# Hybrid attention layer with a feed-forward network using seven block products

A Trainium2 kernel in Tile, and a series of changes to it. Each change is traced through the code, then its result is given.

The kernel computes windowed and forgetting attention with meta tokens, a mixing projection, and a gated feed-forward network over 1024 rows of width 1024. In the mixing projection and the feed-forward network each float32 operand is split into a high and a low float32r part, and three matmuls per pair of operand tiles accumulate in PSUM. The gate and up matrices are multiplied in 22 blocks of seven Winograd-style products. For the first blocks the products "11" and "12" are issued ahead, between the transposes, and the partial sums of the blocks in `SNAP` are copied out of PSUM. Semaphores and slot waits are generated from tracked accesses, while `pe`, `act`, `dve` and `pool` are pinned to program order after `pinned.update(PINB)`, so a slot must be freed by work that does not stand behind its next writer.

## The inputs

The reference program's inputs, by name, type and shape:

~~~text
x: float32 [1, 1024, 1024]
meta_tokens: float32 [16, 1024]
rel_bias: float32 [32, 8]
ln_pre_mix: float32 [1, 1024]
ln_post_mix: float32 [1, 1024]
ln_pre_ffn: float32 [1, 1024]
ln_post_ffn: float32 [1, 1024]
w_in: float32 [1, 1024, 2312]
b_forget: float32 [1, 8]
sinks: float32 [1, 8]
w_out: float32 [1, 1024, 1024]
w_gate_up: float32 [1, 1024, 5632]
w_down: float32 [1, 2816, 1024]
~~~

## The kernel

This version passes the check below. Parts that the changes do not touch are left out, as marked.

~~~python
import itertools
import math
from collections import deque
from contextlib import ExitStack
import numpy as np
import concourse.bass as bass
import concourse.tile as tile
from concourse import mybir
from concourse.masks import make_identity
from concourse._compat import with_exitstack
F32 = mybir.dt.float32
F32R = mybir.dt.float32r
AF = mybir.ActivationFunctionType
ALU = mybir.AluOpType
AX = mybir.AxisListType
PSUM = bass.MemoryType.PSUM
DRAM = bass.MemoryType.DRAM
P = 128
D = 1024
SEQ = 1024
NM = 16
L = SEQ + NM
HD = 64
NK = D // P
NT = SEQ // P
DFF = 2816
NF = DFF // P
NP = NF // 2
HALF = 512
EPS = 1e-6
NEG = -1e30
N_BUCKETS = 32
MAX_DISTANCE = 128
SEL_LO = 64
SEL_ROWS = SEL_LO + N_BUCKETS + 1
WV = 383
W0 = 271
VL = WV + W0 + NM
VROW = VL + 2
BW = 272
WSLOT = 144
PE_NS = 0.423
TR_NS = 109.0
FILL_FIRST = 0.0
FILL_RATE0 = 0.0
FILL_WINDOW = 1.3
FILL_FORGET = 1.2
FILL_LAST = 2.0
AHEAD = 0.65
LAT_P = 4000.0
LAT_W = 7000.0
LAT_O = 1900.0
LAT_T = 2500.0
PINB = {"pe", "act", "dve", "pool"}
Q_HI_AT = 3
Q_LO_AT = 5
TICK = (1500, 0, 1500, 1500, 3000, 2500, 3000, 1500)
TICK_LAST = 1500.0
BIAS_AT = 5
N_EARLY = 2
PAD_LEFT = 72
PAD_RIGHT = 24
CHUNKS = ((0, 272), (272, 384), (656, 384))
# ... lines 64 to 80 left out
def raw_ap(t, offset, dims):
    return bass.AP(tensor=t.tensor, offset=t.offset + offset, ap=[list(d) for d in dims])
@with_exitstack
def hymba_kernel(ctx, tc, x, meta, rel_bias, g_pre_mix, g_post_mix, g_pre_ffn, g_post_ffn,
# ... lines 85 to 88 left out
        def __init__(self, eng, name):
            self.eng, self.name = eng, name
        def __getattr__(self, op):
            fn = getattr(self.eng, op)
            def call(*a, **k):
                i = fn(*a, **k)
                if self.name in pinned:
                    tc.keep_in_program_order(i)
                return i
# ... lines 98 to 100 left out
    def open_pool(name, side, **kw):
        st = ExitStack()
        p = st.enter_context(tc.tile_pool(name=name, bufs=1, side=side, reuse_waits="tile", **kw))
        return p, st
    def f(ap):
        return ap.bitcast(F32)
    def split(src, hi, lo, hi_src=None):
        act.copy(hi, src if hi_src is None else hi_src)
        dve.tensor_tensor(lo, src, f(hi), op=ALU.subtract)
    def split_weights(src, hi, lo, n=1, lo_eng=None):
        m = src.shape[1] // n
        for i in range(n):
            c = slice(i * m, (i + 1) * m)
            pool.tensor_scalar(hi[:, c], src[:, c], 1.0, 1.0, op0=ALU.mult, op1=ALU.mult)
            (lo_eng or dve).tensor_tensor(lo[:, c], src[:, c], f(hi[:, c]), op=ALU.subtract)
    dram = ctx.enter_context(tc.tile_pool(name="dram", bufs=1, space=DRAM))
    cp = ctx.enter_context(tc.tile_pool(name="consts", bufs=1, side="left"))
    ws = ctx.enter_context(tc.tile_pool(name="wstage", bufs=1, side="right"))
    def raw_tile(name, shape=(P, NK, P)):
        return ws.tile(list(shape), F32, name=name, tag="raw", bufs=3)
    mhalf = cp.tile([P, 1], F32, name="mhalf")
    pool.memset(mhalf, -0.5)
    nsink = cp.tile([P, 8], F32, name="nsink")
    bfb = cp.tile([P, 8], F32, name="bfb")
    pool.memset(cp.tile([P, PAD_LEFT], F32, name="pad_left"), 0.0)
    mix71 = cp.tile([P, 2, 512], F32R, name="mix71")
    ident = cp.tile([P, P], F32, name="ident")
    make_identity(nc, ident)
    bias_dram = dram.tile([8, P, VROW], F32, name="bias_dram")
    cum_dram = dram.tile([8, L], F32, name="cum_dram")
    mix_dram = dram.tile([D, SEQ], F32, name="mix_dram")
    h1_dram = dram.tile([SEQ, D], F32, name="h1_dram")
    act_dram = {n: [dram.tile([P, HALF], F32, name=f"act{n}_{i}") for i in range(NP)] for n in ("11", "12", "22", "1", "2", "3", "4")}
    down_dram = {n: [dram.tile([P, HALF], F32, name=f"down{n}_{i}") for i in range(NP)] for n in ("1", "2", "3", "4")}
    def rstd_of(ss, pl, name):
        v = pl.tile([P, 1], F32, name=name + "v", tag="rsv", bufs=4)
        r = pl.tile([P, 1], F32, name=name + "r", tag="rsr", bufs=4)
        pool.tensor_scalar(v, ss, 1.0 / D, EPS, op0=ALU.mult, op1=ALU.add)
        pool.tensor_tensor(r, v, mhalf, op=ALU.pow)
        return r
    hnp, hn_st = open_pool("hn", "right")
    hnh = hnp.tile([P, NK, L], F32R, name="hnh")
    hnl = hnp.tile([P, NK, L], F32R, name="hnl")
    pool.memset(hnp.tile([P, NM], F32, name="pad_hn"), 0.0)
    ap_, att_st = open_pool("att", "left")
    va = ap_.tile([P, NT, 2, P], F32R, name="va", tag="v", bufs=2)
    qs_of = {0: [ap_.tile([P, SEQ], F32R, name=f"qsa0{e}", tag="qs", bufs=4) for e in "eo"]}
    kda = [ap_.tile([P, NT, WSLOT], F32R, name=f"kda{g}", tag="kd", bufs=3) for g in range(2)]
    kla = [ap_.tile([P, NT, WSLOT], F32R, name=f"kla{g}", tag="kl", bufs=4) for g in range(2)]
    ptm = [ap_.tile([P, 512], F32R, name=f"ptm{i}") for i in range(2)]
    vmt = [ap_.tile([P, 2, P], F32R, name=f"vm{i}") for i in range(3)]
# ... lines 152 to 154 left out
    psA_pool = psA.enter_context(tc.tile_pool(name="psA", bufs=1, space=PSUM, reuse_waits="tile"))
    def ps(tag, name, shape=(P, 512)):
        tag, n = {"S": ("X", 5), "T": ("X", 5), "O": ("O", 1), "G": ("G", 2)}[tag]
        return psA_pool.tile(list(shape), F32, name=name, tag=tag, bufs=n)
# ... lines 159 to 162 left out
    def load_in(later=False):
# ... lines 164 to 166 left out
        if c0 == 640:
            both = ap_.tile([P, 2, NK, P], F32R, name="wva", tag="v", bufs=2)
            hi, lo = both[:, 0], both[:, 1]
        else:
            hi = ws.tile([P, NK, WSLOT], F32R, name=f"wih{c0}", tag="whl", bufs=4)[:, :, :P]
            lo = ws.tile([P, NK, WSLOT], F32R, name=f"wil{c0}", tag="whl", bufs=4)[:, :, :P]
        w_ready.append((hi, lo))
        if later:
            return (lambda: pool.tensor_scalar(hi, raw, 1.0, 1.0, op0=ALU.mult, op1=ALU.mult),
                    lambda eng: eng.tensor_tensor(lo, raw, f(hi), op=ALU.subtract))
        split_weights(raw, hi, lo, 1, pool)
    def take_w(c0):
        i = w_order.index(c0)
        while len(w_ready) < min(i + 2, len(w_order)):
            load_in()
        return w_ready[i]
    xt_of = {}
    def load_x(t, pl, tag, bufs=3):
        xt_of[t] = pl.tile([P, D], F32, name=f"xt{t}", tag=tag, bufs=bufs)
        sp.dma_start(xt_of[t][:NM] if t < 0 else xt_of[t], meta if t < 0 else x[0, t * P:(t + 1) * P, :])
    grow = ap_.tile([1, D], F32, name="grow", tag="P", bufs=4)
# ... lines 188 to 197 left out
    sel = ap_.tile([N_BUCKETS + 1, VL], F32, name="sel", tag="kd", bufs=3)
    sp.dma_start(sel, selector)
    tabx = ap_.tile([SEL_ROWS, 8], F32, name="tabx")
# ... lines 201 to 207 left out
    pool.memset(ws.tile([P, PAD_RIGHT], F32, name="pad_right", tag="pad", bufs=1), 0.0)
    pinned.update(("pe", "act", "dve", "pool"))
    gpre = ap_.tile([P, D], F32, name="gpre", tag="cum", bufs=2)
    ones = ap_.tile([1, P], F32, name="ones", tag="tmp", bufs=1)
# ... lines 212 to 217 left out
    selr = ap_.tile([SEL_ROWS, VL], F32R, name="selr", tag="cum", bufs=2)
    tabr = ap_.tile([SEL_ROWS, 8], F32R, name="tabr")
    def split_bias():
        pool.memset(f(selr[N_BUCKETS:SEL_LO]), 0.0)
        for r in (0, SEL_LO):
            pool.tensor_scalar(selr[r:r + N_BUCKETS + 1], sel, 1.0, 1.0, op0=ALU.mult, op1=ALU.mult)
        dve.tensor_scalar(tabr, tabx, 1.0, None, op0=ALU.mult)
        dve.tensor_tensor(tabr[SEL_LO:], tabx[SEL_LO:], f(tabr[SEL_LO:]), op=ALU.subtract)
    def bias_vector(h, engines):
        vec = ap_.tile([P, VROW], F32, name=f"vec{h}", tag="qs", bufs=4)
# ... lines 228 to 233 left out
    def norm_sums(t):
        n, xt = NM if t < 0 else P, xt_of[t]
        hn = ap_.tile([P, D], F32, name=f"hn{t}", tag="P", bufs=4)
        ss = ap_.tile([P, 1], F32, name=f"ss{t}", tag="ss", bufs=4)
        act.activation(hn[:n], xt[:n], AF.Square, accum_out=ss[:n])
        v = ap_.tile([P, 1], F32, name=f"nv{t}", tag="rsv", bufs=4)
        r = ap_.tile([P, 1], F32, name=f"nr{t}", tag="rsr", bufs=4)
# ... lines 241 to 243 left out
    def norm_scale(t):
        n, (hn, r) = NM if t < 0 else P, hn_of[t]
        dve.scalar_tensor_tensor(hn[:n], xt_of[t][:n], r[:n], gpre[:n], op0=ALU.mult, op1=ALU.mult)
# ... lines 247 to 257 left out
    def flush():
        while deferred:
            deferred.pop(0)()
# ... lines 261 to 269 left out
    def q_tiles(name):
        return [ap_.tile([P, SEQ], F32R, name=f"qs{name}{e}", tag="qs", bufs=4) for e in "eo"]
    def q_chunk(w, qs, c, name):
# ... lines 273 to 275 left out
        for e in range(2):
            h, l = slice(e * 64, e * 64 + 64), slice(64 - e * 64, 128 - e * 64)
            act.mul(qs[e][h, cs], g[h], 0.125)
            dve.scalar_tensor_tensor(qs[e][l, cs], g[h], 0.125, f(qs[e][h, cs]), op0=ALU.mult, op1=ALU.subtract)
    def v_chunk(w, vt, vm, i, name):
        c0, n = CHUNKS[i]
        g = ps("G", f"pv{name}{i}")
        yield from project(g[:, :n], w, c0, n)
        st = ap_.tile([P, 384], F32, name=f"vst{name}{i}", tag="vst", bufs=1)
        act.copy(st[:, :n], g[:, :n])
        def transposes():
            off = 0
            if i == 0:
                tp = ps("T", f"vtm{name}")
                pe.transpose(tp[0:NM, 0:P], st[:, 0:NM], ident)
                src = tp[0:NM, 0:P].rearrange("t (h d) -> t h d", h=2)
                for r in (0, 32):
                    act.copy(vm[r:r + NM, :, 0:64], src)
                    dve.tensor_tensor(vm[r:r + NM, :, 64:128], src, f(vm[0:NM, :, 0:64]), op=ALU.subtract)
                off = NM
            nt = (n - off) // P
            t0 = (c0 + off - NM) // P
            tp = ps("T", f"vtp{name}{i}", (P, 4, P))
            for j in range(nt):
                pe.transpose(tp[:, j, :], st[:, off + j * P:off + (j + 1) * P], ident)
            src = tp[:, 0:nt, :].rearrange("t j (h d) -> t j h d", h=2)
            split(src, vt[:, t0:t0 + nt, :, 0:64], vt[:, t0:t0 + nt, :, 64:128])
        deferred.append(transposes)
    vma = vmt[0]
    def ka_chunk(w, i):
# ... lines 306 to 308 left out
        for e in range(2):
# ... lines 310 to 312 left out
            if i == 0:
                m = g[h, 0:NM].unsqueeze(1).broadcast_to([64, NT, NM])
                act.copy(kda[e][h, :, 0:NM], m)
                dve.tensor_tensor(kla[e][h, :, 0:NM], m, f(kda[e][h, :, 0:NM]), op=ALU.subtract)
                off = NM
            nt = (n - off) // P
# ... lines 319 to 324 left out
    def run(g):
        for _ in g:
            pass
    ready_tiles = [0]
    def first_chunks():
        for i, tiles in enumerate((1, 4, 7)):
            yield tiles
            if i < 2:
# ... lines 333 to 351 left out
    def warm_up(n):
        w = ps("S", f"warm{len(warm)}", (P, 4, P))
        warm.append(w)
        for i in range(n):
            pe.transpose(w[:, i % 4, :], ident, ident)
    def late_bias():
        for h in range(8):
            bias_vector(h, (dve.tensor_copy, act.copy))
# ... lines 360 to 399 left out
    wf_raw = ap_.tile([P, NK, 8], F32, name="wf_raw", tag="P", bufs=4)
    sp.dma_start(wf_raw, w_in[0, :, 2304:2312].rearrange("(k p) c -> p k c", p=P))
    wf = ap_.tile([P, NK, 16], F32R, name="wf")
    act.copy(wf[:, :, 0:8], wf_raw)
    dve.tensor_tensor(wf[:, :, 8:16], wf_raw, f(wf[:, :, 0:8]), op=ALU.subtract)
    advance(7, 1e9)
    pinned.difference_update(("act", "dve", "pool"))
# ... lines 407 to 423 left out
    def enqueue(label, g):
        queue.append((label, g, []))
    def fill():
        while credit[0] > 0:
            if not fill_step():
                credit[0] = 0.0
    def need(label):
        while label not in done:
            if not fill_step():
                assert label in done, label
# ... lines 434 to 440 left out
    def fill_gates():
        fT = ap_.tile([16, L], F32, name="fT", tag="cum", bufs=2)
# ... lines 443 to 452 left out
    def fill_gates2():
        fT = gate["fT"]
        z, e1, w1, w2 = [ap_.tile([P, 9, 8], F32, name=f"fz{i}", tag=f"fz{i}", bufs=1) for i in range(4)]
# ... lines 456 to 482 left out
    def fill_gates3():
        a1 = gate["a1"]
        spT = ap_.tile([8, L], F32, name="spT", tag="cum", bufs=2)
        for i, ts_ in enumerate(((0, 1, 2, 3), (4, 5, 6, 7), (8,))):
            tp = ps("T", f"stp{i}")
            c0, w = None, 0
# ... lines 489 to 499 left out
    def fill_v():
        wv = take_w(1792)
        vt, vm = ap_.tile([P, NT, 2, P], F32R, name="vb0", tag="v", bufs=2), vmt[1]
        early_v.extend([vt, vm])
        for i in range(3):
            yield from v_chunk(wv, vt, vm, i, "b0")
    def fill_pair(p):
        if p == 0:
            vt, vm = early_v
        else:
            wv = take_w(1792 + p * P)
            vt = ap_.tile([P, NT, 2, P], F32R, name=f"vb{p}", tag="v", bufs=2)
# ... lines 512 to 520 left out
        kl = [ap_.tile([P, L], F32R, name=f"klb{p}{e}", tag="kl", bufs=4) for e in range(2)]
        kd = [ap_.tile([P, L], F32R, name=f"kdb{p}{e}", tag="kd", bufs=3) for e in range(2)]
        yield "att1" if p == 0 else f"att{p + 3}e"
        for i in range(3):
# ... lines 525 to 528 left out
            for e in range(2):
                h, o = slice(e * 64, e * 64 + 64), slice(64 - e * 64, 128 - e * 64)
                act.copy(kd[e][h, cs], g[h, :n])
                dve.tensor_tensor(kl[e][h, cs], g[h, :n], f(kd[e][h, cs]), op=ALU.subtract)
                if i == 2:
                    sp.dma_start(f(kd[e][o]), f(kd[e][h]))
# ... lines 535 to 538 left out
    def o_out(o, cols, half_shape, mix, mcols, e, name):
        h, l = slice(e * 64, e * 64 + 64), slice(64 - e * 64, 128 - e * 64)
        tmp = ap_.tile([P] + half_shape, F32, name=f"ot{name}", tag="tmp", bufs=1)
        act.copy(tmp[h], cols(o, l))
        dve.tensor_tensor(mcols(mix, h), cols(o, h), tmp[h], op=ALU.add)
    def load_bias(c):
        bt = ap_.tile([P, 2, BW + WSLOT], F32, name=f"bt{c}", tag="cum", bufs=2)
# ... lines 546 to 554 left out
        def __init__(self, cost, emit, after, gives=None, latency=0.0, before=None):
            self.cost, self.emit, self.gives, self.latency = cost, emit, gives, latency
            self.reads = after, before
        def ready(self):
            return max(ready_at.get(k, 0) for k in self.reads) <= clock[0]
    pm_i = [0]
    bias_of = {}
    def next_pm():
        pm_i[0] += 1
        return ptm[pm_i[0] % 2]
    class Window:
        def __init__(self, c, u):
            self.c, self.u = c, u
            self.label = f"q{c}"
        def rate(self):
            return FILL_WINDOW
        def prepare(self):
            if self.u == 0:
                bias_of[self.c] = load_bias(self.c)
        def scores(self):
# ... lines 575 to 578 left out
            self.p = pt_ = ap_.tile([P, 4, BW], F32, name=f"P{c}{u}", tag="P", bufs=4)
            mx, ls, nm, es = [ap_.tile([P, 2, 2], F32, name=f"{x}{c}{u}", tag=x, bufs=4) for x in ("mx", "ls", "nm", "es")]
            nsb = nsink[:, 2 * c:2 * c + 2].unsqueeze(1).broadcast_to([P, 2, 2])
            def row(j, e):
# ... lines 583 to 597 left out
                if e == 1 and j == 1:
                    dve.tensor_tensor(es, nm, nsb, op=ALU.subtract)
                    act.activation(es, es, AF.Exp)
                    dve.tensor_tensor(ls, ls, es, op=ALU.add)
# ... lines 602 to 608 left out
        def outputs(self):
# ... lines 610 to 614 left out
            def t_meta():
# ... lines 616 to 619 left out
                act.copy(pm[0:NM], tm)
                dve.tensor_tensor(pm[32:32 + NM], tm, f(pm[0:NM]), op=ALU.subtract)
            def t_win(w):
                r0 = 2 if (u == 0 and w == 0) else 0
# ... lines 624 to 626 left out
                pts[w] = ap_.tile([P, 2, 512], F32R, name=f"PT{c}{u}{w}", tag="PT", bufs=3)
                split(tp[:, r0:, :].rearrange("p a b -> p (a b)"), pts[w][:, 0, r0 * P:], pts[w][:, 1, r0 * P:])
            def pv_meta():
                ref["o"] = ps("O", f"o{c}{u}")
                pe.matmul(ref["o"], vma[:, g, :], pm, start=True, stop=False)
            def pv(w):
# ... lines 633 to 641 left out
                if w == 1:
                    mix = ap_.tile([P, 256], F32, name=f"mx_{c}{u}", tag="mix", bufs=2)
# ... lines 644 to 652 left out
    class Forget:
        def __init__(self, p, e, j):
            self.p, self.e, self.j = p, e, j
            self.label = f"p{p}"
        def rate(self):
            return FILL_FORGET if self.p < 3 else FILL_LAST
        def prepare(self):
            h = 2 * self.p + self.e
            if self.j == 0:
                cum_of[h] = ap_.tile([P, L], F32, name=f"cum{h}", tag="cum", bufs=2)
                sp.dma_start(cum_of[h], cum_dram[h].partition_broadcast(P))
        def scores(self):
# ... lines 665 to 671 left out
            def block(i):
# ... lines 673 to 679 left out
                def begin():
                    st["cd"] = cd = ap_.tile([P, P + NM], F32, name=f"cd{name}{i}", tag="cd", bufs=2)
                    pool.affine_select(out=cd[:, 0:n - d0], in_=ct[:, d0:n], pattern=[[-1, n - d0]],
                                       compare_op=ALU.is_ge, fill=NEG, base=n - d0 - P, channel_multiplier=1)
                    st["p"] = ap_.tile([P, 4 * BW], F32, name=f"PF{name}{i}", tag="P", bufs=4)
                    st["mx"] = ap_.tile([P, 4], F32, name=f"mf{name}{i}", tag="mx", bufs=4)
                    self.pts.append(st["p"])
                def add_max(c0, c1, s, s0, bias):
                    dve.tensor_tensor_reduce(
                        out=st["p"][:, c0:c1], in0=s[:, c0 - s0:c1 - s0], in1=bias, scale=1.0, scalar=NEG,
                        op0=ALU.add, op1=ALU.max, accum_out=st["mx"][:, st["n"]:st["n"] + 1])
                    st["n"] += 1
                def chunk(c0, c1):
# ... lines 693 to 702 left out
                    if c1 == n:
                        nm = ap_.tile([P, 1], F32, name=f"nf{name}{i}", tag="nm", bufs=4)
                        ls = ap_.tile([P, 1], F32, name=f"lf{name}{i}", tag="ls", bufs=4)
# ... lines 706 to 717 left out
        def outputs(self):
# ... lines 719 to 724 left out
            def oc():
                return fo[name][:, (j % 2) * 256:(j % 2) * 256 + 256]
            def t_meta():
                tp = ps("T", f"tmf{name}{j}")
                for i in range(2):
                    pe.transpose(tp[0:NM, i * P:(i + 1) * P], pts[i][:, 0:NM], ident)
                act.copy(pm[0:NM, 0:256], tp[0:NM, 0:256])
                dve.tensor_tensor(pm[32:32 + NM, 0:256], tp[0:NM, 0:256], f(pm[0:NM, 0:256]), op=ALU.subtract)
            def t_keys(k2):
                tp = ps("T", f"tf{name}{j}{k2}")
# ... lines 735 to 742 left out
                ptt[k2] = ap_.tile([P, 2, 512], F32R, name=f"PTf{name}{j}{k2}", tag="PT", bufs=3)
                split(tp[:, :w], ptt[k2][:, 0, :w], ptt[k2][:, 1, :w])
            def pv_meta():
                if j % 2 == 0:
                    fo[name] = ps("O", f"of{name}{j}")
                pe.matmul(oc(), vm[:, e, :], pm[:, 0:256], start=True, stop=False)
            def pv(k2):
# ... lines 750 to 756 left out
                if k2 == j and j % 2 == 1:
                    mix = ap_.tile([P, 512], F32, name=f"mxf{name}{j}", tag="mix", bufs=2)
# ... lines 759 to 797 left out
    def load_rows(w, r, pl, tag, bufs, name, eng=0):
        raw = raw_tile(f"r{name}", (P, D))
        sp.dma_start(raw, w[r * P:(r + 1) * P, :])
        hi = pl.tile([P, D], F32R, name=f"h{name}", tag=tag, bufs=bufs)
        lo = pl.tile([P, D], F32R, name=f"l{name}", tag=tag, bufs=bufs)
        split_weights(raw, hi, lo, 1, (dve, pool)[eng])
        return hi, lo
    def down_parts(dst, acts, ws_, t, half):
        n = len(acts)
        hs = slice(half * 512, half * 512 + 512)
        ts_ = slice(t * P, (t + 1) * P)
        for i, ((ah, al), (wh, wl)) in enumerate(zip(acts, ws_)):
            pe.matmul(dst, ah[:, ts_], wh[:, hs], start=i == 0, stop=False)
            pe.matmul(dst, ah[:, ts_], wl[:, hs], start=False, stop=False)
# ... lines 812 to 814 left out
    def down(*a):
        for _ in down_parts(*a):
            pass
    def rows_to_y(name, acts, wos, tiles, first, cost):
        for t in tiles:
            for half in range(2):
                g = ps("G", f"{name}{t}{half}")
                down(g, acts, wos, t, half)
                ys = y_of[t][:, half * 512:half * 512 + 512]
                if first:
                    act.copy(ys, g)
                else:
                    dve.tensor_tensor(ys, g, ys, op=ALU.add)
                yield cost
    def load_wo(c):
        pair = wap.tile([P, 2, D], F32R, name=f"wo{c}", tag="wo", bufs=4)
        return load_parts(w_out[0], c, pair[:, 0], pair[:, 1], f"wo{c}")
    def load_parts(w, r, hi, lo, name, eng=0):
        raw = raw_tile(f"r{name}", (P, D))
        sp.dma_start(raw, w[r * P:(r + 1) * P, :])
        split_weights(raw, hi, lo, 1, (dve, pool)[eng])
        return hi, lo
    def load_out_1(c):
        w = load_parts(w_out[0], c, ap_.tile([P, D], F32R, name=f"woh{c}", tag="kd", bufs=3),
                       ap_.tile([P, D], F32R, name=f"wol{c}", tag="kl", bufs=4), f"wo{c}")
        if c == 0:
            m = load_parts(mix_dram, c, *[ap_.tile([P, D], F32R, name=f"ma{x}{c}", tag="qs", bufs=4) for x in "hl"], f"ma{c}")
# ... lines 842 to 844 left out
    def load_out_2():
        w1 = load_wo(1)
        m1 = load_rows(mix_dram, 1, ws, "whl", 4, "ma1")
        return [m1], [w1]
    def load_out_3():
        w2 = load_wo(2)
        both = ap_.tile([P, 2, D], F32R, name="mab", tag="v", bufs=2)
        m2 = load_parts(mix_dram, 2, both[:, 0], both[:, 1], "ma2")
        return [m2], [w2]
    wos_b = []
    mix7 = [ap_.tile([P, 2, 512], F32R, name="mix70", tag="qs", bufs=4), mix71]
    def load_mix_part(ch, c, m):
        raw = raw_tile(f"mb{ch}{c}", (P, 512))
        sp.dma_start(raw, mix_dram[c * P:(c + 1) * P, ch * 512:(ch + 1) * 512])
        split_weights(raw, m[:, 0], m[:, 1], 1, pool if ch else dve)
        return m[:, 0], m[:, 1]
# ... lines 861 to 863 left out
    def square_sum(t, name, to):
        ss = ws.tile([P, 1], F32, name=f"s{name}{t}", tag="ssy", bufs=4)
        act.activation(to, y_of[t], AF.Square, accum_out=ss)
        r_of[t] = rstd_of(ss, ws, f"{name}{t}")
    def post_norm(t):
        y = y_of[t]
        dve.scalar_tensor_tensor(y, y, r_of[t], gpost[0], op0=ALU.mult, op1=ALU.mult)
        dve.tensor_tensor(y, y, xt_of[t], op=ALU.add)
        sp.dma_start(h1_dram[t * P:(t + 1) * P, :], y)
# ... lines 873 to 880 left out
    def fox_and_norm(*a):
        norms = deque()
        for i, cost in enumerate(rows_to_y(*a)):
            yield cost
            for g in list(norms):
# ... lines 886 to 891 left out
    def load_out_fox():
        w6, w7 = [load_wo(c) for c in (6, 7)]
        m6 = load_mix_part(0, 6, ap_.tile([P, 2, 512], F32R, name="mbq", tag="qs", bufs=4))
        pair = ap_.tile([P, 2, 2, 512], F32R, name="mbp", tag="v", bufs=2)
        m4, m5 = [load_mix_part(0, c, pair[:, c - 4]) for c in (4, 5)]
        w4, w5 = [load_wo(c) for c in (4, 5)]
        mh.extend(load_mix_part(1, c, ws.tile([P, 2, 512], F32R, name=f"mbh{c}", tag="whl", bufs=4)) for c in (4, 5, 6))
        mh.append((mix7[1][:, 0], mix7[1][:, 1]))
        wos_b.extend((w4, w5, w6, w7))
        gpost.append(ws.tile([P, D], F32, name="gpost", tag="whl", bufs=4))
# ... lines 902 to 920 left out
    def begin_unit(un):
        if un.label == "p0":
            need("gates")
        need(un.label)
        un.prepare()
        return un.scores()
# ... lines 927 to 930 left out
    for i, un in enumerate(units):
# ... lines 932 to 934 left out
        if yp is None and "p3" in done:
# ... lines 936 to 938 left out
            y_of.extend(yp.tile([P, D], F32, name=f"y{t}") for t in range(NT))
# ... lines 940 to 961 left out
    b_op = {n: [h2p.tile([P, 4, HALF], F32R, name=f"b{n}{x}") for x in "hl"] for n in ("11", "21", "22")}
    t3l = h2p.tile([P, 4, HALF], F32R, name="bt3l")
    snp, snap_st = open_pool("snap", "left")
    bp, b_st = open_pool("bst", "left")
    gfb = bp.tile([P, D], F32, name="gfb", tag="gfb", bufs=1)
    sp.dma_start(gfb, g_pre_ffn[0].partition_broadcast(P))
    psB_st = ExitStack()
    psB = psB_st.enter_context(tc.tile_pool(name="psB", bufs=1, space=PSUM, reuse_waits="tile"))
    def half_out(t, half):
        g = psB.tile([P, 512], F32, name=f"pz{t}{half}", tag="G", bufs=6)
        yield from down_parts(g, mh, wos_b, t - 4, half)
        ys = y_of[t][:, half * 512:half * 512 + 512]
        yield lambda: dve.tensor_tensor(ys, g, ys, op=ALU.add)
    for t in range(2, NT, 2):
        pair = h2p.tile([P, 2, D], F32, name=f"xt{t}", tag="late", bufs=3)
# ... lines 977 to 979 left out
    def second_norm(t):
        y = y_of[t]
        dve.scalar_tensor_tensor(y, y, r_of[t], gfb, op0=ALU.mult, op1=ALU.mult)
    def halves(t):
        return y_of[t][:, 0:HALF], y_of[t][:, HALF:]
    def combine_rows(t):
        (b11, b21), (b12, b22) = halves(t - 4), halves(t)
        t3, t1, t2, t4 = c = [bp.tile([P, HALF], F32, name=f"c{n}_{t}", tag="cb", bufs=6) for n in (3, 1, 2, 4)]
        rows_of[t] = dict(zip(("t3", "t1", "t2", "t4"), c))
        def first():
            pool.tensor_tensor(t3, b22, b12, op=ALU.subtract)
            pool.tensor_tensor(t1, b12, b11, op=ALU.subtract)
        return (first, lambda: pool.tensor_tensor(t2, t3, b11, op=ALU.add),
                lambda: dve.tensor_tensor(t4, b21, t2, op=ALU.subtract))
    rows_of = {}
    def transposes(src, n, t, between=lambda: None):
        tp = psB.tile([P, 4, P], F32, name=f"tz{n}{t}", tag="T", bufs=2)
        for j in range(4):
            pe.transpose(tp[:, j, :], src[:, j * P:(j + 1) * P], ident)
        cs = slice(t % 4 * P, (t % 4 + 1) * P)
        hi, lo = [x[:, :, cs] for x in b_op[n]]
        act.copy(hi, tp)
        between()
        dve.tensor_tensor(lo, tp, f(hi), op=ALU.subtract)
    op_homes = iter("gggg" + "wwww" + "gg" + "ggwww" + "oooow" + "ggggo" + "wwwwo" + "ggggo" + ("wwwwooo" + "ggggooo") * NF)
    o_n = [0]
    def op_tile(name):
        home = next(op_homes)
        if home == "o":
            o_n[0] += 1
            if o_n[0] % 4 == 0:
                return mix71.rearrange("p a (k c) -> p a k c", k=4)
            return opp.tile([P, 2, 4, P], F32R, name=name, tag="op", bufs=3)
        pl, tag = (gup, "gu") if home == "g" else (ws, "whl")
        return pl.tile([P, 2, 4, P], F32R, name=name, tag=tag, bufs=4)
    def load_gu(f_, x):
        raw = raw_tile(f"wg{'gu'[x]}{f_}")
        c0 = x * DFF + f_ * P
        sp.dma_start(raw, w_gate_up[0, :, c0:c0 + P].rearrange("(k p) c -> p k c", p=P))
        return raw
    a_op = {}
    def split_op(f_, n, src, eng=None):
# ... lines 1022 to 1024 left out
        else:
            act.copy(o[:, 0], src)
        dve.tensor_tensor(o[:, 1], src, f(o[:, 0]), op=ALU.subtract)
    def prepare_gate(f_, eng):
        raw = load_gu(f_, 0)
        def parts():
            for n, k in (("11", 0), ("12", 4)):
                split_op(f_, n, raw[:, k:k + 4], eng)
                yield
        return parts()
    def combos(f_, homes):
        g, u = load_gu(f_, 0), load_gu(f_, 1)
        a11, a12, a21, a22 = g[:, 0:4], g[:, 4:8], u[:, 0:4], u[:, 4:8]
        c1, c2 = [homes(f"cw{f_}{i}") for i in range(2)]
        s1, s2, s3, s4 = c1[:, 0], c1[:, 1], c2[:, 0], c2[:, 1]
        blocks_of[f_] = {"11": a11, "12": a12, "22": a22, "s1": s1, "s2": s2, "s3": s3, "s4": s4}
        def first():
            pool.tensor_tensor(s1, a21, a22, op=ALU.add)
            pool.tensor_tensor(s2, s1, a11, op=ALU.subtract)
        def second():
            pool.tensor_tensor(s3, a11, a21, op=ALU.subtract)
            pool.tensor_tensor(s4, a12, s2, op=ALU.subtract)
        return first, second
    blocks_of = {}
    def cw_tile(name):
        return fp.tile([P, 2, 4, P], F32, name=name, tag="cw", bufs=2)
    def split_block(f_, n):
        split_op(f_, n, blocks_of[f_][n])
    def product(dst, f_, an, bn, fresh, last, part=None):
        (bh, bl), a = b_op[bn], a_op[f_, an]
        for k in range(4) if part is None else range(2 * part, 2 * part + 2):
            pe.matmul(dst, a[:, 0, k], bh[:, k], start=fresh and k == 0, stop=False, skip_group_check=True)
            pe.matmul(dst, a[:, 0, k], bl[:, k], start=False, stop=False, skip_group_check=True)
            pe.matmul(dst, a[:, 1, k], bh[:, k], start=False, stop=last and k == 3, skip_group_check=True)
    def bank(name, tag="G"):
        return psB.tile([P, HALF], F32, name=name, tag=tag, bufs=6 if tag == "G" else 2)
    banks = {}
    N_AHEAD, SNAP = 5, (3, 4)
    p1_of, early_of = {}, {}
    def first_products(f_):
        for i, (an, bn) in ((1, ("11", "11")), (3, ("12", "21"))):
            banks[f_, i] = b = bank(f"q{i}_{f_}")
            for part in range(2):
                product(b, f_, an, bn, True, i == 3, part)
                if part == 0:
                    yield None
            if f_ not in SNAP:
                yield lambda: None
            elif i == 1:
                both = snp.tile([P, 2, HALF], F32, name=f"early{f_}")
                p1_of[f_], early_of[f_] = both[:, 0], both[:, 1]
                yield lambda f_=f_, b=b: act.copy(p1_of[f_], b)
            else:
                yield lambda f_=f_, b=b: dve.tensor_tensor(early_of[f_], b, p1_of[f_], op=ALU.add)
    def blocks():
        for t in range(4, 8):
            for half in range(2):
                yield from half_out(t, half)
        for f_ in SNAP + tuple(f_ for f_ in range(N_AHEAD) if f_ not in SNAP):
            yield from first_products(f_)
    work = blocks()
    follow = []
    def unit(n=1):
        for _ in range(n):
            got = next(work, None)
            for x in follow:
                x()
            follow[:] = [got] if got else []
    def first_sum(t):
        if 2 <= t < NT:
            square_sum(t, "ry", junk[0])
    pinned.update(PINB)
    first_sum(2)
    preps = {0: 3, 1: 4, 4: 0, 5: 1, 6: 2}
    for n in range(4):
        gate = prepare_gate(preps[n], act) if n in preps else None
        if n:
            square_sum(n + 1, "rh", junk[0])
        unit(2)
        second_norm(n)
        if n:
            transposes(halves(n - 1)[0], "11", n - 1)
        unit()
        if n:
            transposes(halves(n - 1)[1], "21", n - 1)
        unit()
        post_norm(n + 2)
        first_sum(n + 3)
# ... lines 1113 to 1115 left out
    for n in range(4, 10):
        gate = prepare_gate(preps[n], act) if n in preps else None
        if n < 7:
            square_sum(n + 1, "rh", junk[0])
        if n == 6:
            b_op["t2"], b_op["t4"] = [[wap.tile([P, 4, HALF], F32R, name=f"bt{i}{x}", tag="wo", bufs=4) for x in "hl"]
                                      for i in (2, 4)]
            t1h, t1l, t3h = [h2p.tile([P, 4, HALF], F32R, name=f"b{x}", tag="late", bufs=3) for x in ("t1h", "t1l", "t3h")]
            b_op["t1"], b_op["t3"] = (t1h, t1l), (t3h, t3l)
        if n >= 6:
            late = rows_of[n - 2]
            transposes(late["t3"], "t3", n - 2, third[n - 2])
        if n < NT:
            second_norm(n)
        if 5 <= n < 9:
            first, second, third[n - 1] = combine_rows(n - 1)
            first()
        if n == 4:
            transposes(halves(3)[0], "11", 3)
        unit()
        if n >= 6:
            transposes(late["t1"], "t1", n - 2, (lambda: post_norm(n + 2)) if n + 2 < NT else lambda: None)
        elif n == 5:
            transposes(halves(4)[1], "22", 4, lambda: post_norm(7))
        else:
            post_norm(6)
        unit()
        if n == 4:
            transposes(halves(3)[1], "21", 3)
# ... lines 1145 to 1149 left out
        if n == 7:
            early = iter((raw_tile("cw00", (P, 2, 4, P)), bp.tile([P, 2, 4, P], F32, name="cw01", tag="gfb", bufs=1)))
            pending = combos(0, lambda name: next(early))
            pending[0]()
        elif n == 8:
            pending[1]()
        unit()
        if n >= 6:
            transposes(late["t2"], "t2", n - 2)
        if n >= 7:
            unit()
        if n >= 6:
            transposes(late["t4"], "t4", n - 2)
        if gate:
            run(gate)
    unit(20)
    for n in ("s1", "s2", "s4", "s3", "22"):
        split_block(0, n)
    b_st.close()
    y_st.close()
    fp, f_st = open_pool("ffn", "right")
    opp, op_st = open_pool("op", "left")
    s_of, p5_of = {}, {}
    def s_tile(f_, c):
        s_of[f_, c] = fp.tile([P, HALF], F32, name=f"s{f_}{c}", tag="s", bufs=6)
        return s_of[f_, c]
    def after(f_, n):
        b1, b2, b3 = [banks.get((f_, i)) for i in (1, 2, 3)]
        p1 = p1_of.get(f_)
        def read(to, b):
            if p1 is None:
                act.copy(to, b)
            else:
                dve.tensor_tensor(to, b, p1, op=ALU.add)
        if n == 1:
            act.copy(s_tile(f_, 0), b1)
        elif n == 5:
            p5_of[f_] = fp.tile([P, HALF], F32, name=f"p5_{f_}", tag="p5", bufs=2)
            read(p5_of[f_], b2)
        elif n == 6:
            read(s_tile(f_, 1), b1)
        elif n in (2, 3):
            s = s_of[f_, n - 2]
# ... lines 1193 to 1196 left out
        else:
# ... lines 1198 to 1200 left out
            dve.tensor_tensor(s_of[f_, 1], p5_of[f_], s_of[f_, 1], op=ALU.mult)
    recipe = {1: (1, "11", "11", True, False), 5: (2, "s1", "t1", True, False), 6: (1, "s2", "t2", False, False),
              2: (3, "12", "21", True, True), 7: (1, "s3", "t3", False, False), 3: (2, "s4", "22", False, True),
              4: (1, "22", "t4", False, True)}
    def multiply(f_, n, beside=lambda: None):
        i, an, bn, fresh, last = recipe[n]
        if n == 6 and f_ in SNAP:
            banks[f_, 1], fresh = bank(f"q4_{f_}"), True
        if (f_, i) not in banks:
            banks[f_, i] = bank(f"q{i}_{f_}", "T" if i == 2 and f_ < 2 else "G")
        product(banks[f_, i], f_, an, bn, fresh, last)
        if f_ >= N_AHEAD:
            beside()
        after(f_, n)
        if f_ < N_AHEAD:
            beside()
    def combined(name, tag, op, a, b):
        r = fp.tile([P, HALF], F32, name=name, tag=tag, bufs=2)
        pool.tensor_tensor(r, a, b, op=op)
        return r
    def store_acts(i):
# ... lines 1222 to 1225 left out
        sp.dma_start(act_dram["1"][i], s1)
        s2 = combined(f"s2_{i}", "S", ALU.subtract, s1, a11)
        sp.dma_start(act_dram["2"][i], s2)
        pool.tensor_tensor(a21, a11, a21, op=ALU.subtract)
        sp.dma_start(act_dram["3"][i], a21)
        s4 = combined(f"s4_{i}", "S", ALU.subtract, a12, s2)
        sp.dma_start(act_dram["4"][i], s4)
    def store_down(i):
        r = fp.tile([P, 2, 2, HALF], F32, name=f"rd{i}", tag="rd", bufs=1)
        sp.dma_start(r, w_down[0, 2 * i * P:2 * (i + 1) * P, :].rearrange("(j p) (h c) -> p j h c", p=P, h=2))
        (b11, b12), (b21, b22) = [[r[:, j, h] for h in range(2)] for j in range(2)]
        pool.tensor_tensor(b22, b22, b12, op=ALU.subtract)
        pool.tensor_tensor(b12, b12, b11, op=ALU.subtract)
        pool.tensor_tensor(b11, b22, b11, op=ALU.add)
        pool.tensor_tensor(b21, b21, b11, op=ALU.subtract)
        for n, x in (("1", b12), ("2", b11), ("3", b22), ("4", b21)):
            sp.dma_start(down_dram[n][i], x)
    def block(j, h):
        return [w_down[0, (2 * i + j) * P:(2 * i + j + 1) * P, h * HALF:(h + 1) * HALF] for i in range(NP)]
    prods = [(act_dram["11"], block(0, 0), "X", True), (act_dram["1"], down_dram["1"], "Y", True),
             (act_dram["2"], down_dram["2"], "X", False), (act_dram["4"], block(1, 1), "Y", False),
# ... lines 1247 to 1251 left out
    def load(n):
        q, i = steps[n]
        raw_of[n] = r = raw_tile(f"rab{n}", (P, 2, HALF)) if n < 3 else sp_.tile([P, 2, HALF], F32, name=f"rab{n}", tag="r", bufs=4)
        for k, src in enumerate(prods[q][:2]):
            sp.dma_start(r[:, k], src[i])
    def split_step(n):
        r = raw_of.pop(n)
        parts_of[n] = []
        for k in range(2):
            if n < n_last:
                pl, tag = (gup, "gu") if n % 4 < 2 else (ws, "whl")
                hl = pl.tile([P, 2, HALF], F32R, name=f"hl{n}{k}", tag=tag, bufs=4)
            else:
                hl = last.tile([P, 2, HALF], F32R, name=f"hl{n}{k}")
            act.copy(hl[:, 0], r[:, k])
            dve.tensor_tensor(hl[:, 1], r[:, k], f(hl[:, 0]), op=ALU.subtract)
            parts_of[n].append(hl)
    held = None
    pending = combos(1, cw_tile)
    for f_ in range(NF):
        ahead = f_ < N_AHEAD
        order = (5, 6, 3, 7, 4) if ahead else (1, 5, 6, 2, 7, 3, 4)
        names = ("s1", "s2", "s4", "s3", "22") if f_ + 1 < N_AHEAD else ("11", "s1", "s2", "12", "s3", "s4", "22")
        parts = [lambda: [load(n) for n in range(3)]] + [lambda: None] + [lambda n=n: split_step(n) for n in range(3)]
        if f_ + 1 < NF:
            first, second = pending
            parts = [lambda n=n: split_block(f_ + 1, n) for n in names]
            if len(order) < len(names):
                s2, s3 = parts[1:3], parts[3:5]
                parts = [parts[0], lambda: [c() for c in s2], lambda: [c() for c in s3]] + parts[5:]
            s0, s1 = parts[0:2]
            parts[0] = lambda: (first(), s0())
            parts[1] = lambda: (second(), s1())
        parts = iter(parts)
        for i, n in enumerate(order):
            if n == 4 and ahead:
                held = f_
                next(parts, lambda: None)()
                continue
            if i == 0 and ahead:
                if f_ in SNAP:
                    s_of[f_, 0] = early_of[f_]
                    act.activation(early_of[f_], early_of[f_], AF.Silu)
                else:
                    after(f_, 1)
                    after(f_, 2)
            multiply(f_, n, next(parts, lambda: None))
            if i == 0 and held is not None and held != f_:
                multiply(held, 4)
                held = None
        if f_ + 2 < NF:
            pending = combos(f_ + 2, cw_tile)
        j = f_ - 1
# ... lines 1305 to 1316 left out
    psC = ctx.enter_context(tc.tile_pool(name="psC", bufs=1, space=PSUM, reuse_waits="tile"))
# ... lines 1318 to 1320 left out
    y = [rows.tile([P, D], F32, name=f"ff{t}") for t in range(NT)]
    gpost2 = rows.tile([P, D], F32, name="gpost2")
    X = [psC.tile([P, HALF], F32, name=f"px{i}", tag="X0" if i < 2 else "X1", bufs=2) for i in range(2)]
    Y = [psC.tile([P, HALF], F32, name=f"py{i}", tag="Y", bufs=4) for i in range(4)]
    X += [psC.tile([P, HALF], F32, name=f"px{i}", tag="X1", bufs=2) for i in range(2, 4)]
    def products(n, tiles):
# ... lines 1327 to 1329 left out
        for t in tiles:
            ts_ = slice(t * P, (t + 1) * P)
            for k, (ah, bh) in enumerate(((0, 0), (0, 1), (1, 0))):
                pe.matmul(banks[t], a[:, ah, ts_], b[:, bh], start=fresh and i == 0 and k == 0,
                          stop=i == NP - 1 and k == 2, skip_group_check=True)
    def half(t, h):
        return y[t][:, h * HALF:(h + 1) * HALF]
    sums, h1_of = {}, {}
    def half_sum(t, h, src):
        if t not in sums:
            sums[t] = rows.tile([P, 2], F32, name=f"sf{t}")
        junk = rows.tile([P, HALF], F32, name=f"jk{t}{h}", tag="jk", bufs=2)
        act.activation(junk, src, AF.Square, accum_out=sums[t][:, h:h + 1])
        dve.tensor_tensor(half(t, h), src, gpost2[:, h * HALF:(h + 1) * HALF], op=ALU.mult)
    def load_h1(t):
        h1_of[t] = raw_tile(f"h1{t}", (P, D))
        sp.dma_start(h1_of[t], h1_dram[t * P:(t + 1) * P, :])
    def last_norm(t):
        sa = rows.tile([P, 1], F32, name=f"sa{t}")
        dve.tensor_tensor(sa, sums[t][:, 0:1], sums[t][:, 1:2], op=ALU.add)
        r = rstd_of(sa, ws, f"rf{t}")
        for h in range(2):
            hs = slice(h * HALF, (h + 1) * HALF)
            dve.scalar_tensor_tensor(half(t, h), half(t, h), r, h1_of[t][:, hs], op0=ALU.mult, op1=ALU.add)
            sp.dma_start(out[0, t * P:(t + 1) * P, hs], half(t, h))
# ... lines 1355 to 1374 left out
    LOAD, SPLIT = 6, 3
    done_load = done_split = 3
    early = n_last
    for n in range(n_last):
        while done_load <= min(n + LOAD, n_last - 1):
# ... lines 1380 to 1386 left out
        if n in (7, 18, 29):
            load_h1((n - 7) // 11)
        if n >= NP and n % 5 == 0 and early < len(steps):
            load(early)
            split_step(early)
            early += 1
        products(n, range(4))
        q, i = steps[n]
        if i == NP - 1:
            product_done(q)
    while early < len(steps):
        load(early)
        split_step(early)
        early += 1
    for t in range(4):
        load_h1(t + 4)
# ... lines 1403 to 1410 left out
_INS = ["x", "meta_tokens", "rel_bias", "ln_pre_mix", "ln_post_mix", "ln_pre_ffn", "ln_post_ffn",
        "w_in", "b_forget", "sinks", "w_out", "w_gate_up", "w_down"]
_OUTS = [((1, 1024, 1024), "float32")]
def kernel(**inputs):
# ... lines 1415 to 1418 left out
    for name in _INS + ["selector"]:
        a = bias_selector() if name == "selector" else np.ascontiguousarray(inputs[name])
        arrays[f"in_{name}_dram"] = a
        args.append(nc.dram_tensor(f"in_{name}_dram", a.shape, mybir.dt.from_np(a.dtype), kind="ExternalInput").ap())
    for i, (shape, dtype) in enumerate(_OUTS):
        args.append(nc.dram_tensor(f"out_{i}_dram", shape, mybir.dt.from_np(np.dtype(dtype)), kind="ExternalOutput").ap())
# ... lines 1425 to 1430 left out
~~~

## The check

Each version is built for the chip and then run in the instruction-level simulator with its race detector on. The run must end, and the outputs must be finite and agree with the reference within bounds. A version can fail by a data race (a PSUM bank conflict among them), a semaphore race, a deadlock, NaN or inf, wrong values, a read of memory that it has not written, or a refusal by the build. The simulator fills memory that was never written with NaN and refuses most reads of bytes that still belong to an earlier tile. Tile gives a tile its slot at its first write; tiles of one tag take their slots in the order in which the code first writes them, while other ready work may be reordered; a deadlock over slots is found when the kernel is built.

## Change 1, to the kernel above

~~~diff
--- before.py
+++ after.py
@@ -984,13 +984,13 @@
         return y_of[t][:, 0:HALF], y_of[t][:, HALF:]
     def combine_rows(t):
         (b11, b21), (b12, b22) = halves(t - 4), halves(t)
-        t3, t1, t2, t4 = c = [bp.tile([P, HALF], F32, name=f"c{n}_{t}", tag="cb", bufs=6) for n in (3, 1, 2, 4)]
-        rows_of[t] = dict(zip(("t3", "t1", "t2", "t4"), c))
+        t3, t1 = [bp.tile([P, HALF], F32, name=f"c{n}_{t}", tag="cb", bufs=4) for n in (3, 1)]
+        rows_of[t] = {"t3": t3, "t1": t1, "t2": b11, "t4": b21}
         def first():
             pool.tensor_tensor(t3, b22, b12, op=ALU.subtract)
             pool.tensor_tensor(t1, b12, b11, op=ALU.subtract)
-        return (first, lambda: pool.tensor_tensor(t2, t3, b11, op=ALU.add),
-                lambda: dve.tensor_tensor(t4, b21, t2, op=ALU.subtract))
+        return (first, lambda: pool.tensor_tensor(b11, t3, b11, op=ALU.add),
+                lambda: dve.tensor_tensor(b21, b21, b11, op=ALU.subtract))
     rows_of = {}
     def transposes(src, n, t, between=lambda: None):
         tp = psB.tile([P, 4, P], F32, name=f"tz{n}{t}", tag="T", bufs=2)
@@ -1001,7 +1001,7 @@
         act.copy(hi, tp)
         between()
         dve.tensor_tensor(lo, tp, f(hi), op=ALU.subtract)
-    op_homes = iter("gggg" + "wwww" + "gg" + "ggwww" + "oooow" + "ggggo" + "wwwwo" + "ggggo" + ("wwwwooo" + "ggggooo") * NF)
+    op_homes = iter("gggg" + "wwww" + "gggg" + "wwwwg" + "oooog" + "wwwwo" + "ggggo" + "wwwwo" + "ggggo" + ("wwwwooo" + "ggggooo") * NF)
     o_n = [0]
     def op_tile(name):
         home = next(op_homes)
@@ -1059,8 +1059,19 @@
     def bank(name, tag="G"):
         return psB.tile([P, HALF], F32, name=name, tag=tag, bufs=6 if tag == "G" else 2)
     banks = {}
-    N_AHEAD, SNAP = 5, (3, 4)
+    N_AHEAD, SNAP = 6, (3, 4, 5)
     p1_of, early_of = {}, {}
+    snap_dram = dram.tile([P, 2, HALF], F32, name="snap_dram")
+    def keep(f_, b):
+        dve.tensor_tensor(early_of[f_], b, p1_of[f_], op=ALU.add)
+        if f_ == 5:
+            for i, x in enumerate((p1_of[f_], early_of[f_])):
+                sp.dma_start(snap_dram[:, i], x)
+    def bring_back(f_):
+        early_of[f_] = s_tile(f_, 0)
+        p1_of[f_] = fp.tile([P, HALF], F32, name=f"p1_{f_}", tag="s", bufs=6)
+        for i, x in enumerate((p1_of[f_], early_of[f_])):
+            sp.dma_start(x, snap_dram[:, i])
     def first_products(f_):
         for i, (an, bn) in ((1, ("11", "11")), (3, ("12", "21"))):
             banks[f_, i] = b = bank(f"q{i}_{f_}")
@@ -1071,11 +1082,11 @@
             if f_ not in SNAP:
                 yield lambda: None
             elif i == 1:
-                both = snp.tile([P, 2, HALF], F32, name=f"early{f_}")
+                both = (snp if f_ < 5 else bp).tile([P, 2, HALF], F32, name=f"early{f_}")
                 p1_of[f_], early_of[f_] = both[:, 0], both[:, 1]
                 yield lambda f_=f_, b=b: act.copy(p1_of[f_], b)
             else:
-                yield lambda f_=f_, b=b: dve.tensor_tensor(early_of[f_], b, p1_of[f_], op=ALU.add)
+                yield lambda f_=f_, b=b: keep(f_, b)
     def blocks():
         for t in range(4, 8):
             for half in range(2):
@@ -1095,7 +1106,7 @@
             square_sum(t, "ry", junk[0])
     pinned.update(PINB)
     first_sum(2)
-    preps = {0: 3, 1: 4, 4: 0, 5: 1, 6: 2}
+    preps = {0: 3, 1: 4, 4: 5, 5: 0, 6: 1, 7: 2}
     for n in range(4):
         gate = prepare_gate(preps[n], act) if n in preps else None
         if n:
@@ -1156,10 +1167,11 @@
         unit()
         if n >= 6:
             transposes(late["t2"], "t2", n - 2)
-        if n >= 7:
+        if n >= 6:
             unit()
-        if n >= 6:
             transposes(late["t4"], "t4", n - 2)
+        if 7 <= n < 9:
+            unit()
         if gate:
             run(gate)
     unit(20)
@@ -1270,6 +1282,8 @@
     pending = combos(1, cw_tile)
     for f_ in range(NF):
         ahead = f_ < N_AHEAD
+        if f_ == 4:
+            bring_back(5)
         order = (5, 6, 3, 7, 4) if ahead else (1, 5, 6, 2, 7, 3, 4)
         names = ("s1", "s2", "s4", "s3", "22") if f_ + 1 < N_AHEAD else ("11", "s1", "s2", "12", "s3", "s4", "22")
         parts = [lambda: [load(n) for n in range(3)]] + [lambda: None] + [lambda n=n: split_step(n) for n in range(3)]
~~~

The change computes `t2` and `t4` in place over `b11` and `b21`, re-deals `op_homes`, reorders the gate preparation, and takes a sixth block ahead whose partial sums travel through `snap_dram`. Two things are to be checked: whether each operand from `op_tile` gets a slot whose earlier reader does not depend on it, and whether `bring_back(5)` restores `p1_of[5]` and `early_of[5]` before block 5 reads them.

`preps` draws the gate operands of blocks 3, 4, 5, 0, 1, 2 as "gggg", "wwww", "gggg". `blocks()` multiplies 3 and 4 first, so 1 and 2 succeed them in the four "gu" slots. After `unit(20)` block 0's "wwwwg" succeeds gates 5, 0 and 1, all multiplied. In the loop s1, s2, s4, s3 are multiplied in their block's own trip and "22" by `multiply(held, 4)` in the next. Block 2's "wwww" therefore succeeds block 0's in trip 1. Block 3's "gggg" succeeds gate 2, then block 0's "22", and at `i == 3` block 1's, multiplied at `i == 0`. Every earlier reader precedes the write. The in-place writes come from `n == 5` on, after the last "11" and "21" transposes at `n == 4`.

`keep(5, b)` runs from `follow` before `b_st.close()` and stores both halves. At `f_ == 4` `bring_back(5)` loads them, after those stores by the tracked dependency on `snap_dram`. Of six "s" slots blocks 2 and 3 hold three, the restored tiles two, `s_tile(4, 1)` one. Block 5 first reads at `f_ == 5`, so it reads restored sums.

Verdict: it passes the check.

Result: the version passed the check.

## Change 2, on top of change 1

~~~diff
--- before.py
+++ after.py
@@ -1086,7 +1086,7 @@
                 p1_of[f_], early_of[f_] = both[:, 0], both[:, 1]
                 yield lambda f_=f_, b=b: act.copy(p1_of[f_], b)
             else:
-                yield lambda f_=f_, b=b: keep(f_, b)
+                yield lambda f_=f_, b=b: dve.tensor_tensor(early_of[f_], b, p1_of[f_], op=ALU.add)
     def blocks():
         for t in range(4, 8):
             for half in range(2):
~~~

The change replaces the call of `keep` in `first_products` with the bare addition into `early_of[f_]`, and leaves `bring_back` and its call as they are. Two things are to be checked: whether the deferred addition binds the `f_` and `b` of its own block, and whether all of `snap_dram` that `bring_back(5)` loads has been written by then.

`unit` runs a closure from `follow` one unit after the generator yielded it, when `first_products` has already moved on. The signature `lambda f_=f_, b=b:` stores both names as defaults. The addition for block 5 thus reads its own bank `q3_5` and `p1_of[5]` and writes `early_of[5]`, the second half of its tile in `bp`; `unit(20)` flushes any closure left. The first place holds.

`snap_dram` is a DRAM tile of [128, 2, 512]. In the version it starts from, its only writer is `sp.dma_start(snap_dram[:, i], x)` inside `keep`, under `if f_ == 5:`. With this edit no line calls `keep`, so neither half is ever stored. The loop still calls `bring_back(5)` at `f_ == 4`. It renames `early_of[5]` and `p1_of[5]` to fresh "s" tiles and fills them from `snap_dram[:, i]`. The first of these loads takes 128 × 512 values of never-written memory, all NaN in the simulator. On a chip, too, these loads would not bring block 5's sums.

Verdict: it produces NaN or inf.

Result: the version produced NaN or inf.

~~~text
NonfiniteError: snap_dram_6569 has 65536 nan elements, 100%
~~~

## Change 3, to the kernel above

~~~diff
--- before.py
+++ after.py
@@ -1001,7 +1001,7 @@
         act.copy(hi, tp)
         between()
         dve.tensor_tensor(lo, tp, f(hi), op=ALU.subtract)
-    op_homes = iter("gggg" + "wwww" + "gg" + "ggwww" + "oooow" + "ggggo" + "wwwwo" + "ggggo" + ("wwwwooo" + "ggggooo") * NF)
+    op_homes = iter("gggg" + "wwww" + "gggg" + "wwwwg" + "oooog" + "wwwwo" + "ggggo" + "wwwwo" + "ggggo" + ("wwwwooo" + "ggggooo") * NF)
     o_n = [0]
     def op_tile(name):
         home = next(op_homes)
~~~

The change replaces the opening part of the `op_homes` string with a longer one and leaves `N_AHEAD`, `SNAP` and `preps` as they are. Two things are to be checked: whether every "gu" and "whl" operand takes a slot whose previous operand has its last product earlier in program order, and whether each "o" is drawn after `opp` opens and with `mix71` free for rewriting.

Gates 3, 4, 0, 1, 2 and block 0's five operands draw fifteen letters, "ggggwwwwggggwww" in both strings. Blocks 1 to 5 then draw "wgooo", "ogwww", "woggg", "gowww", "woggggo". For an ahead block s1 to s4 are multiplied in its own trip, "22" at `i == 0` of the next. In "gu", block 3's three succeed s1 and s2 of block 0 and s2 of 1; block 5's four, in trip 4, succeed 3's s4, s3, "22" and 4's s1. In "whl", block 2's and block 4's three succeed operands of 0, 1 and 2, 3 likewise. Block 21 now sits in "gu": `split_step(0)` at `i == 2` and `split_step(1)` at `i == 3` follow the products that free two slots each.

The first "o" is block 1's s4, at `f_ == 0`, after `open_pool("op", "left")`. `mix71` goes to block 2's s1, then 5's "22", then 7's s3, in trips 1, 4, 6; the previous readers are `half_out`, trip 2 and trip 5. All are earlier.

Verdict: it passes the check.

Result: the version passed the check.
